# A change to a kernel

A Trainium2 kernel in raw Bass. Each change is traced through the code before it is run; then its result is given, and at the end why.

## The inputs

From the reference program:

~~~python
D_MODEL = 1024
BATCH = 1
SEQ = 512
DEPTH = 1
N_META = 16
CHUNK = 64
N_PAD = CHUNK - N_META
GLA_HEADS = 4
GLA_DK = 128
GLA_DV = 256
GLA_KEY = GLA_HEADS * GLA_DK
GLA_VAL = GLA_HEADS * GLA_DV
GATE_RANK = 16
GATE_TAU = 16.0
SSM_WIDTH = D_MODEL
SSM_GROUP = 16
SSM_GROUPS = SSM_WIDTH // SSM_GROUP
SSM_STATE = 64
D_FF = 4 * D_MODEL
EPS = 1e-6
Q_END = GLA_KEY
K_END = Q_END + GLA_KEY
V_END = K_END + GLA_VAL
R_END = V_END + GLA_VAL
A_END = R_END + GATE_RANK
U_END = A_END + SSM_WIDTH
G1_END = U_END + D_MODEL
IN_WIDTH = G1_END + D_MODEL
N_HEADS = 8
QK_NOPE_DIM = 64
QK_ROPE_DIM = 32
V_HEAD_DIM = 64
Q_LORA_RANK = 384
KV_LORA_RANK = 256
ROPE_BASE = 10000.0
Q_BLOCK = 128
QK_DIM = QK_NOPE_DIM + QK_ROPE_DIM
ATTN_WIDTH = N_HEADS * V_HEAD_DIM
CONV_CHANNELS = 512
CONV_KERNEL = 31
N_GROUPS = 4
EXPERTS_PER_GROUP = 8
TOP_K_IN_GROUP = 2
D_EXPERT = 128
IN_COLS = Q_LORA_RANK + KV_LORA_RANK + QK_ROPE_DIM + 2 * CONV_CHANNELS + 2 * D_MODEL
def setup_inputs(seed=0):
    out = dict(first_inputs(seed))
    for name, value in second_inputs(seed + 1).items():
        if name != "x":
            out[name + "_2"] = value
    return out
def setup_inputs(seed=0):
    import zlib
    import numpy as np
    out = dict(_drawn_inputs(seed))
    spreads = {}
    factors = {'a_re': 8.0,
     'b_re': 3.301,
     'b_im': 3.365,
     'c_re': 3.314,
     'c_im': 3.359,
     'b_glu': 4.515,
     'ada_b_2': 5.447,
     'norm1_g_2': 8.0,
     'norm2_g_2': 8.0,
     'q_norm_g_2': 8.0,
     'w_uq_2': 4.716,
     'kv_norm_g_2': 8.0,
     'conv_b_2': 8.0,
     'conv_ln_g_2': 8.0,
     'conv_ln_b_2': 8.0,
     'router_group_b_2': 8.0,
     'router_expert_b_2': 8.0,
     'final_norm_g_2': 2.754}
    for name, (base, spread) in spreads.items():
        noise = np.random.default_rng([zlib.crc32(name.encode()), seed]).standard_normal(out[name].shape)
        drawn = base * np.exp(spread * noise) if base else spread * noise
        out[name] = __import__('jax').numpy.asarray(drawn.astype(out[name].dtype))
    for name, factor in factors.items():
        out[name] = (out[name] * factor).astype(out[name].dtype)
    return out
~~~

## The kernel

This version passes the check below. Parts that the changes do not touch are left out, as marked.

~~~python
from contextlib import ExitStack
import math
import numpy as np
import concourse.bass as bass
from concourse import mybir
F32 = mybir.dt.float32
I32 = mybir.dt.int32
U32 = mybir.dt.uint32
F32R = mybir.dt.float32r
BF16 = mybir.dt.bfloat16
ALU = mybir.AluOpType
ACT = mybir.ActivationFunctionType
# ... lines 13 to 36 left out
PLAN = ([("k", i) for i in range(2)] + [("v", i) for i in range(4)] + [("q", i) for i in range(2)]
        + [("u", i) for i in range(4)] + [("r", i) for i in range(4)] + [("zg", i) for i in range(4)]
        + [("zs", 0), ("zs", 1)] + [("og", i) for i in range(4)])
for _j in range(4):
    PLAN += [("glua", _j), ("glub", _j)] + ([("zs", _j + 1)] if _j in (1, 2) else [])
PLAN += [("wo", i) for i in range(4)]
_a = 0
for _h in range(2):
    for _i in range(16):
        PLAN.append(("f1", 8 * _h + _i) if _i < 8 else ("f2", 8 * _h + _i - 8))
        if _i % 4 != 3:
            PLAN.append(("ada", _a))
            _a += 1
PLAN += [("cin", i) for i in range(4)] + [("lat", i) for i in range(3)]
PLAN += [("ga", i) for i in range(4)] + [("gc", i) for i in range(4)]
PLAN += [("uq", 0), ("uq", 1), ("kv", 0), ("oa", 0), ("oa", 1), ("oc", 0), ("oc", 1)] + [("wo2", i) for i in range(4)]
NU = len(PLAN)
# ... lines 54 to 66 left out
SPL = [n for n in range(NU) if PLAN[n][0] not in WHOLE]
ORDER = {n: k for k, n in enumerate(SPL)}
UNIT = {p: n for n, p in enumerate(PLAN)}
POOL_LOW = {UNIT[p] for p in [("zg", i) for i in range(4)] + [("zs", 0), ("zs", 1)] + [("cin", 3)]
# ... lines 71 to 88 left out
    def wait_ge(self, sem, value):
        if value > self.met.get(sem.name, 0):
            self.g.wait_ge(sem, value)
            self.met[sem.name] = value
# ... lines 93 to 100 left out
        before = self.tenant.get(i)
# ... lines 102 to 110 left out
    def at(self, *tile):
        return self.banks[self.place[tile]][:, :]
def program(nc, W, wmoe, mcst, vecs, cst, xT, wal, wgu, bc, rw, posr, posc, xslot, yslot, prep, bbar, ushuf, yshuf, out):
    ctx = ExitStack()
    with ctx:
# ... lines 116 to 141 left out
        def at(*name):
            if not counted:
                return values.get(name, (pe_done, 0))
            return values[name]
# ... lines 146 to 207 left out
        X, nrm, Z = tile("x", 4096, 8, 512), tile("norm_tmp", 8192, 4, 512), tile("z", 10240, 8, 512)
        rs, x2 = nrm[:, 3, :], tile("x_square", 36872, 512)
        rx, z4 = small[:, 16:20], small[:, 20:24]
# ... lines 211 to 240 left out
        OHL, OHT = nrm[:, 3, :].rearrange("p (m s) -> p m s", m=4), con("reset")[:, 0:512]
# ... lines 242 to 259 left out
        TK, TC = (slice(0, 256), slice(256, 512)), (slice(0, 2), slice(2, 4))
# ... lines 261 to 295 left out
        def tensor(g):
# ... lines 297 to 343 left out
            halves = [(n, xnh[:, :, lo:hi], xnl[:, :, lo:hi]) for n, (lo, hi) in enumerate(HALVES)]
# ... lines 345 to 347 left out
            for k in range(8):
                p.wait_ge(*at("sq", k))
                mm(ba, ones, sq[:, k % 4, 0:512], k == 0, k == 7)
                mm(bb[:, 0:16], ones, sq[:, k % 4, 512:NT], k == 0, k == 7).then_inc(*p.sig(("ms", 0), ("ms", 1), ("summed", k)))
# ... lines 352 to 355 left out
            for h, (lo, hi) in enumerate(HALVES):
                b = fresh("alow", h)[0:16, 0:hi - lo]
                p.wait_ge(*at("wal"))
                for k in range(8):
                    t = three(b, walh[:, k, :], wall[:, k, :], xnh[:, k, lo:hi], xnl[:, k, lo:hi], k == 0, k == 7)
                t.then_inc(*p.sig(("alow", h)))
                banks.close("alow", h)
            for half in range(2):
                for kg in range(2):
                    n = UNIT["v", 2 * half + kg]
                    wh, wl = weights(n, 4, 2048)
                    p.wait_ge(*at("low", n))
                    for m in range(5):
                        lo, hi = (16 + 128 * m, 144 + 128 * m) if m < 4 else (0, 16)
                        b = fresh("v", half, m) if kg == 0 else banks.at("v", half, m)
                        b = b if m < 4 else b[0:16, :]
                        for k in range(4):
                            t = three(b, xnh[:, 4 * kg + k, lo:hi], xnl[:, 4 * kg + k, lo:hi], wh[:, k, :], wl[:, k, :],
                                      kg == 0 and k == 0, kg == 1 and k == 3)
                        t.then_inc(*p.sig(("v", half, m), ("used", n)))
                        if kg:
                            banks.close("v", half, m)
                if half == 0:
                    p.wait_ge(*at("a_low"))
                    p.wait_ge(wgu_landed, 16)
                    for h in range(4):
                        for z, (lo, hi) in enumerate(HALVES):
                            b = fresh("gate", h, z)[:, 0:hi - lo]
                            mm(b, wgut[0:16, 128 * h:128 * h + 128], alow[0:16, lo:hi], True, True).then_inc(*p.sig(("gate", h, z)))
# ... lines 385 to 528 left out
            def sum_by_token(name, x, k=7, first=0):
                b = fresh(name) if k == first else banks.at(name)
                p.wait_ge(*at(name, "square", k))
                for m in range(4):
                    t = mm(b[:, m:m + 1], x[:, 128 * m:128 * m + 128], ones[:, 0:1], k == first and m == 0, k == 7)
                t.then_inc(*p.sig((name,), (name, "summed", k)))
# ... lines 535 to 543 left out
            def sum_half(name, z, x, first=True, last=True):
                b = fresh(name, z) if first else banks.at(name, z)
                for m in range(2):
                    t = mm(b[:, m:m + 1], x[:, 128 * m:128 * m + 128], ones[:, 0:1], first and m == 0, last)
                t.then_inc(*p.sig((name, z)))
                if last:
                    banks.close(name, z)
            def spread_half(name, z):
                b = fresh(name, "scale", z)
                p.wait_ge(*at("inverse", name, z))
                for m in range(2):
                    t = mm(b[:, 128 * m:128 * m + 128], rt4[:, 2 * z + m:2 * z + m + 1].to_broadcast([128, 128]), ident, True, True)
                t.then_inc(*p.sig((name, "scale", z)))
                banks.close(name, "scale", z)
            def in_halves(name, xh, xl, rows, beside):
                for z in range(2):
                    for i in range(2):
# ... lines 561 to 564 left out
                        for k in range(8):
                            p.wait_ge(*at(rows, k, z))
                            for j in range(2):
                                m = slice(128 * j, 128 * j + 128)
                                t = three(grown[j], wh[:, k, m], wl[:, k, m], xh[:, k, TK[z]], xl[:, k, TK[z]], k == 0, k == 7)
# ... lines 570 to 577 left out
            sum_by_token("mix_post", nrm[:, 2, :], first=7)
# ... lines 579 to 588 left out
            for hf in range(2):
                for i in range(16 - 2 * hf):
                    if i < 8:
                        n = 8 * hf + i
                        linear("f1", n, [(0, hh, hl)], each="h_split", after=column)
                        if (hf, i) == (1, 0):
                            b = fresh("ffn_pre")
                            p.wait_ge(*at("ffn_pre", "x_summed", 7))
                            for m in range(4):
                                t = mm(b[:, m:m + 1], x2[:, 128 * m:128 * m + 128], ones[:, 0:1], m == 0, m == 3)
                            t.then_inc(*p.sig(("ffn_pre",)))
                            banks.close("ffn_pre")
                        if (hf, i) == (1, 7):
                            p.end("end", "f1", "pe")
                    else:
                        c, kg = (i - 8) // 2, (i - 8) % 2
                        n = UNIT["f2", 8 * hf + i - 8]
                        wh, wl = weights(n, 8, 2048)
                        p.wait_ge(*at("low", n))
                        p.wait_ge(*at("f_split", 16 * hf + 8 * kg + 7))
                        for j in range(2):
                            b = fresh("f2", hf, 2 * c + j) if kg == 0 else banks.at("f2", hf, 2 * c + j)
                            for k in range(8):
                                t = three(b, wh[:, k, 128 * j:128 * j + 128], wl[:, k, 128 * j:128 * j + 128],
                                          fh[:, 8 * kg + k, :], fl[:, 8 * kg + k, :], kg == 0 and k == 0, kg == 1 and k == 7)
                                if k == 7:
                                    t.then_inc(*p.sig(("f2", hf, 2 * c + j), ("used", n), ("f_read", hf)))
                                if column:
                                    column(8 * j + k)
                            if kg:
                                banks.close("f2", hf, 2 * c + j)
                    n = UNIT["f1", 8 * hf + i] if i < 8 else UNIT["f2", 8 * hf + i - 8]
                    column = None
                    if PLAN[n + 1][0] == "ada" and PLAN[n + 1][1] % 8 == 7:
                        p.wait_ge(*at("ada_sum", PLAN[n + 1][1]))
                        column = modulation(PLAN[n + 1][1] // 8)
            def row_sum(k, z):
                p.wait_ge(*at("attn_pre", "square", k, z))
                sum_half("attn_pre", z, mt[:, k, TK[z]], k == 0, k == 7)
            for z in range(2):
                for kg in range(2):
                    n = UNIT["f2", 14 + kg]
                    wh, wl = weights(n, 8, 2048)
                    p.wait_ge(*at("low", n))
                    if (z, kg) == (1, 0):
                        p.wait_ge(*at("ada_sum", 23))
                        column = modulation(2)
                    for j in range(2):
                        b = fresh("f2", 1, 6 + j, z) if kg == 0 else banks.at("f2", 1, 6 + j, z)
                        for k in range(8):
                            t = three(b[:, 0:256], wh[:, k, 128 * j:128 * j + 128], wl[:, k, 128 * j:128 * j + 128],
                                      fh[:, 8 * kg + k, TK[z]], fl[:, 8 * kg + k, TK[z]], kg == 0 and k == 0, kg == 1 and k == 7)
                            if k == 7:
# ... lines 642 to 665 stand in the diff
                if (z, i, k) == (0, 1, 7):
                    row_sum(7, 1)
                    spread_half("attn_pre", 1)
            hb = [(0, hh2, hl2)]
            in_halves("cin", hh2, hl2, "h2_split", second_half)
            for i in range(2, 4):
                linear("cin", i, hb)
            for i in range(3):
                linear("lat", i, hb)
                if i == 0:
                    lent["conv"] = banks.take("conv")[1]
            linear("ga", 0, hb)
            sqs = [acc[:, 0, :], acc[:, 1, :], nrm[:, 0, :], nrm[:, 1, :], nrm[:, 2, :]]
            for name, lo, n in (("q_ms", 0, 3), ("kv_ms", 3, 2)):
                b = fresh(name)
                p.wait_ge(*at("lat_square", 4))
                for k in range(lo, lo + n):
                    t = mm(b, ones, sqs[k], k == lo, k == lo + n - 1)
                t.then_inc(*p.sig((name,)))
                banks.close(name)
            for i in range(1, 4):
                linear("ga", i, hb)
            for i in range(4):
                linear("gc", i, hb)
            p.end("end", "gates", "pe")
            for i in range(2):
                p.wait_ge(*at("lat_split", 2))
                linear("uq", i, [(0, qlh, qll)], 3, 1536)
            nkv = UNIT["kv", 0]
            wh, wl = weights(nkv, 2, 2048)
            p.wait_ge(*at("low", nkv))
            p.wait_ge(*at("lat_split", 4))
            for j in range(4):
                b = fresh("kh", j)
                for k in range(2):
                    t = three(b, wh[:, k, 128 * j:128 * j + 128], wl[:, k, 128 * j:128 * j + 128], kvh[:, k, :], kvl[:, k, :], k == 0, k == 1)
                t.then_inc(*p.sig(("kh", j)))
                banks.close("kh", j)
            p.end("end", "heads", "pe")
            def scores(h):
                p.wait_ge(*at("kh_ready"))
                p.wait_ge(*at("nope_ready"))
                p.wait_ge(*at("rope_ready"))
                p.wait_ge(*at("kpe_ready"))
                for m in range(4):
                    b = fresh("s", h, m)
                    mm(b, QH[0:96, h, 128 * m:128 * m + 128], KH[0:96, h, :], True, True).then_inc(*p.sig(("s", h, m), ("scored", h)))
# ... lines 713 to 748 left out
            for pr in range(4):
# ... lines 750 to 754 left out
                if pr == 1:
                    b = fresh("conv_var")
                    p.wait_ge(*at("conv_square"))
                    for c in range(4):
                        t = mm(b, ones, nrm[:, c, :], c == 0, c == 3)
# ... lines 760 to 784 left out
            sum_by_token("moe_pre", nrm[:, 2, :], first=7)
# ... lines 786 to 904 left out
        def scalar(g):
# ... lines 906 to 911 left out
            def next_high(name, i):
                k = ORDER[UNIT[name, i]] + 1
                if k < len(SPL):
                    high(SPL[k])
# ... lines 916 to 932 left out
            for k in range(8):
                a.wait_ge(x_landed[k // 2], 16)
                if k > 3:
                    a.wait_ge(*at("summed", k - 4))
# ... lines 937 to 970 left out
            for h in range(4):
                for z, (lo, hi) in enumerate(HALVES):
                    a.wait_ge(*at("gate", h, z))
                    g.activation(e1[:, h, lo:hi], banks.at("gate", h, z)[:, 0:hi - lo], ACT.Abs, bias=bg[:, h:h + 1]).then_inc(*a.sig(("gate_abs", h, z)))
# ... lines 975 to 1123 left out
            def mixed_high(lo):
                for k in range(lo, lo + 4):
# ... lines 1126 to 1172 left out
            def square(name, k, x):
                if k > 2:
                    a.wait_ge(*at(name, "summed", k - 3))
                g.activation(nrm[:, k % 3, :], x, ACT.Square).then_inc(*a.sig((name, "square", k)))
            def square_half(name, j, z, x):
                a.wait_ge(*(at(name, "added", j - 2, z) if (name, j) in (("mix_post", 6), ("mix_post", 7)) else at(name, "added", j - 2)))
                g.activation(nrm[:, j % 2, TK[z]], x, ACT.Square).then_inc(*a.sig((name, "to_add", j, z)))
            def square_to_add(name, j, x):
                if j > 2:
                    a.wait_ge(*at(name, "added", j - 2))
                g.activation(nrm[:, 2, :] if j == 0 else nrm[:, j % 2, :], x, ACT.Square).then_inc(*a.sig((name, "to_add", j)))
# ... lines 1184 to 1191 left out
            a.wait_ge(*at("end", "glu", "pe"))
            a.wait_ge(*at("end", "glu", "dve"))
            g.activation(cact, vec("c_2"), ACT.Sigmoid).then_inc(*a.sig(("c_sig",)))
            for i in range(4):
                next_high("wo", i)
                if i == 3:
                    root_table()
                for j in (2 * i, 2 * i + 1):
                    b = banks.at("wo", j, 0)
                    a.wait_ge(*at("wo", j, 0))
                    square_to_add("mix_post", j, b)
                    g.activation(Z[:, j, :], b, ACT.Copy).then_inc(*a.sig(("free", "wo", j, 0), ("wo_out", j)))
            root_by_token("mix_post")
            next_high("f1", 0)
            a.wait_ge(*at("end", "wo", "pe"))
            for k in range(8):
                a.wait_ge(*at("ffn_pre", "x", k))
                g.activation(hh[:, k, :], X[:, k, :], ACT.Identity, scale=vec("g_ffn_pre")[:, k:k + 1]).then_inc(*a.sig(("h_high", k)))
            for hf in range(2):
                for i in range(8):
                    if hf or i:
                        next_high("f1", 8 * hf + i)
                    for j in (2 * (8 * hf + i), 2 * (8 * hf + i) + 1):
                        z = j % 2
                        a.wait_ge(*at("relu", j))
                        if hf:
                            a.wait_ge(*at("f_read", 0))
                        g.activation(fh[:, j % 16, :], nrm[:, 2 * z, :], ACT.Square).then_inc(*a.sig(("f_high", j)))
                for i in range(8 - hf):
                    next_high("f2", 8 * hf + i)
                    if i % 2 == 0:
                        continue
                    for j in (i - 1, i):
                        if hf == 0:
                            if j == 0:
                                a.wait_ge(*at("ffn_pre", "x_summed", 7))
                            a.wait_ge(*at("f2", 0, j))
                            g.activation(Z[:, j, :], banks.at("f2", 0, j), ACT.Copy).then_inc(*a.sig(("free", "f2", 0, j), ("f2_half", j)))
                        else:
                            a.wait_ge(*at("f2_out", j))
                            square_to_add("ffn_post", j, Z[:, j, :])
                    if hf and i == 5:
                        root_table()
            def last_square(j, z):
                a.wait_ge(*at("f2_out", j, z))
                square_half("ffn_post", j, z, Z[:, j, TK[z]])
# ... lines 1238 to 1245 stand in the diff
            def h_high(k, z):
                a.wait_ge(*at("h2_value", k, z))
                g.activation(hh2[:, k, TK[z]], mt[:, k, TK[z]], ACT.Identity, bias=ada[0][:, k:k + 1]).then_inc(*a.sig(("h2_high", k, z)))
            def conv_rows(i, z):
                for j in (2 * i, 2 * i + 1):
                    a.wait_ge(*at("cin", j, z))
                    g.activation(CA[:, j, TK[z]], banks.at("cin", j, z)[:, 0:256], ACT.Copy).then_inc(*a.sig(("free", "cin", j, z), ("cin_out", j)))
# ... lines 1253 to 1268 stand in the diff
            root_half("attn_pre", 1)
            for k in range(8):
                h_high(k, 1)
            conv_rows(1, 0)
            next_high("cin", 1)
            conv_rows(0, 1)
            conv_rows(1, 1)
            next_high("cin", 2)
            def conv_gate(i):
                for j in (2 * i, 2 * i + 1):
                    a.wait_ge(*at("cin", j, 0))
                    a.wait_ge(*at("conv_zero"))
                    g.activation(CU[:, j - 4, 30:542], banks.at("cin", j, 0), ACT.Sigmoid).then_inc(*a.sig(("free", "cin", j, 0), ("cin_out", j)))
            a.wait_ge(*at("angles"))
            g.activation(TR[:, 1, :], TR[:, 2, :], ACT.Sin).then_inc(*a.sig(("sin",)))
            g.activation(TR[:, 0, :], TR[:, 2, :], ACT.Abs).then_inc(*a.sig(("cos_abs",)))
            a.wait_ge(*at("cos_angle"))
            g.activation(TR[:, 0, :], TR[:, 0, :], ACT.Sin).then_inc(*a.sig(("cos",)))
            conv_gate(2)
            next_high("cin", 3)
            conv_gate(3)
            for i in range(3):
                next_high("lat", i)
                for j in (2 * i, 2 * i + 1):
                    if j < 5:
                        a.wait_ge(*at("lat", j, 0))
                        g.activation(LAT[:, j, :], banks.at("lat", j, 0), ACT.Copy).then_inc(*a.sig(("free", "lat", j, 0), ("lat_out", j)))
            sqs = [acc[:, 0, :], acc[:, 1, :], nrm[:, 0, :], nrm[:, 1, :], nrm[:, 2, :]]
            for k in range(5):
                a.wait_ge(*at("lat_out", k))
                g.activation(sqs[k], LAT[:, k, :], ACT.Square).then_inc(*a.sig(("lat_square", k)))
            next_high("ga", 0)
            sigmoids("ga", 0, lambda j: GA[:, j, :])
            next_high("ga", 1)
            root(("q_ms",), rs, 384, 512)
            next_high("ga", 2)
            sigmoids("ga", 1, lambda j: GA[:, j, :])
            for name, lo, n, h in (("q_ms", 0, 3, qlh), ("kv_ms", 3, 2, kvh)):
                if lo:
                    next_high("ga", 3)
                    a.wait_ge(*at("lat_value", 2))
                    root((name,), rs, 256, 512)
                    sigmoids("ga", 2, lambda j: GA[:, j, :])
                for k in range(n):
                    a.wait_ge(*at("lat_value", lo + k))
                    g.activation(h[:, k, :], LAT[:, lo + k, :], ACT.Copy).then_inc(*a.sig(("lat_high", lo + k)))
            sigmoids("ga", 3, lambda j: GA[:, j, :])
# ... lines 1316 to 1351 left out
            for h in range(8):
# ... lines 1353 to 1358 left out
                if h == 1:
                    for c in range(4):
                        a.wait_ge(*at("conv_centred", c))
                        g.activation(nrm[:, c, :], CO[:, c, :], ACT.Square).then_inc(*a.sig(("conv_square",)))
# ... lines 1363 to 1369 left out
            for c in range(4):
# ... lines 1371 to 1373 left out
                g.activation(nrm[:, c % 3, :], CO[:, c, :], ACT.Sigmoid).then_inc(*a.sig(("conv_sig", c)))
# ... lines 1375 to 1487 left out
        def low(t, g, n):
            t.wait_ge(*at("high", n))
            hi = wst[:, side(n), 0, :].bitcast(F32)
            g.tensor_tensor(wst[:, side(n), 1, :], ringt[:, n % RING, :], hi, SUB).then_inc(*t.sig(("low", n), ("released", n)))
        def vector(g):
            v = Tally(g, dve_done, values)
            def next_low(name, i):
                k = ORDER[UNIT[name, i]] + 1
                if k < len(SPL) and SPL[k] not in POOL_LOW:
                    low(v, g, SPL[k])
# ... lines 1498 to 1518 left out
            def alow_out():
                for h, (lo, hi) in enumerate(HALVES):
                    v.wait_ge(*at("alow", h))
                    g.tensor_copy(alow[0:16, lo:hi], banks.at("alow", h)[0:16, 0:hi - lo]).then_inc(*v.sig(("free", "alow", h), ("a_low",)))
# ... lines 1523 to 1596 left out
            next_low("k", 0)
# ... lines 1598 to 1616 left out
            next_low("k", 1)
# ... lines 1618 to 1622 left out
            next_low("v", 0)
            for cb in range(4):
                turns(cb)
            next_low("v", 1)
# ... lines 1627 to 1629 left out
            for h in range(4):
                for z, (lo, hi) in enumerate(HALVES):
                    v.wait_ge(*at("gate_abs", h, z))
                    g.tensor_scalar(LA[:, h, lo:hi], banks.at("gate", h, z)[:, 0:hi - lo], bg[:, h:h + 1], 0.0, ADD, ALU.min).then_inc(
                        *v.sig(("free", "gate", h, z)))
            next_low("v", 2)
# ... lines 1636 to 1640 left out
            next_low("v", 3)
# ... lines 1642 to 1679 left out
            next_low("q", 0)
            weights_out(3)
            next_low("q", 1)
# ... lines 1683 to 1720 left out
            next_low("u", 0)
            weights_out(5)
            for h in range(4):
# ... lines 1724 to 1732 left out
                if h < 3:
                    next_low("u", h + 1)
                else:
                    next_low("r", 0)
# ... lines 1737 to 1845 left out
            for cb in range(8):
# ... lines 1847 to 1852 left out
                if cb in (0, 2):
                    next_low("r", 1 + cb // 2)
# ... lines 1855 to 1871 left out
            next_low("zs", 1)
            for i in range(4):
                next_low("og", i)
# ... lines 1875 to 1879 left out
            for i in range(4):
                next_low("glua", i)
# ... lines 1882 to 1886 left out
                next_low("glub", i)
# ... lines 1888 to 1896 left out
                if i in (1, 2):
                    next_low("zs", i + 1)
            v.end("end", "glu", "dve")
            def sums(name, j):
                if j:
                    v.wait_ge(*at(name, "to_add", j))
                    g.tensor_tensor(nrm[:, 2, :], nrm[:, 2, :], nrm[:, j % 2, :], ADD).then_inc(*v.sig((name, "added", j), (name, "square", j)))
                    v.wait_ge(*v.own())
            def sums_half(name, j, z):
                if j:
                    v.wait_ge(*at(name, "to_add", j, z))
                    g.tensor_tensor(nrm[:, 2, TK[z]], nrm[:, 2, TK[z]], nrm[:, j % 2, TK[z]], ADD).then_inc(
                        *v.sig((name, "added", j, z), (name, "square", 7, z)))
                    v.wait_ge(*v.own())
            def inverse_half(name, z, times=None):
                v.wait_ge(*at("root", name, z))
                g.reciprocal(rt4[:, TC[z]], rt4[:, TC[z]]).then_inc(*v.sig(*([] if times is not None else [("inverse", name, z)])))
                if times is not None:
                    v.wait_ge(*v.own())
                    g.tensor_tensor(rt4[:, TC[z]], rt4[:, TC[z]], times[:, TC[z]], MUL).then_inc(*v.sig(("inverse", name, z)))
            def residual_half(name, after, z, gain, then=None, beside=None):
                scale = banks.at(after, "scale", z)[:, 0:256]
                v.wait_ge(*at(after, "scale", z))
                for k in range(10):
                    if k < 8:
# ... lines 1922 to 1926 left out
                        g.scalar_tensor_tensor(out=Z[:, k, TK[z]], in0=Z[:, k, TK[z]], scalar=gain[:, k:k + 1], in1=scale, op0=MUL, op1=MUL).then_inc(
                            *v.sig((name, "z", k, z), ("free", after, "scale", z)))
                        if k % 2 == 0:
                            v.wait_ge(*v.own())
                            g.tensor_tensor(X[:, k, TK[z]], X[:, k, TK[z]], Z[:, k, TK[z]], ADD).then_inc(*v.sig((name, "x", k, z)))
# ... lines 1932 to 1950 left out
                        v.wait_ge(res_landed[1], 16)
                    if k < 8:
                        if name == "ffn_pre":
                            v.wait_ge(*at("wo_out", k))
                        g.scalar_tensor_tensor(out=Z[:, k, :], in0=Z[:, k, :], scalar=gain[:, k:k + 1], in1=scale, op0=MUL, op1=MUL).then_inc(
                            *v.sig((name, "z", k), ("free", after, "scale")))
                        if k % 2 == 0:
                            v.wait_ge(*v.own())
                            g.tensor_tensor(X[:, k, :], X[:, k, :], Z[:, k, :], ADD).then_inc(*v.sig((name, "x", k)))
                    if then and k > 1:
                        then(k - 2)
            def split_h(k):
                if k == 0:
                    v.wait_ge(*at("end", "wo", "pe"))
                v.wait_ge(*at("h_high", k))
                g.scalar_tensor_tensor(out=hl[:, k, :], in0=X[:, k, :], scalar=vec("g_ffn_pre")[:, k:k + 1], in1=hh[:, k, :].bitcast(F32),
                                       op0=MUL, op1=SUB).then_inc(*v.sig(("h_split", k)))
            for i in range(4):
                next_low("wo", i)
                for j in (2 * i, 2 * i + 1):
                    sums("mix_post", j)
            residual("ffn_pre", "mix_post", vec("g_mix_post"), split_h)
            v.wait_ge(*at("c_sig"))
            g.tensor_tensor(cact, cact, vec("c_2"), MUL).then_inc(*v.sig())
            v.wait_ge(*v.own())
            def ada_begin(n):
                q, k = PLAN[n][1] // 8, PLAN[n][1] % 8
                u = ringt[:, n % RING, :]
                v.wait_ge(*landed(n))
                if k == 0:
                    if q:
                        v.wait_ge(*at("ada", q - 1))
                    g.tensor_scalar(adab, u, cact[:, 0:1], None, MUL).then_inc(*v.sig(("released", n)))
                else:
                    v.wait_ge(*at("ada_sum", PLAN[n][1] - 1))
                    g.scalar_tensor_tensor(out=adab, in0=u, scalar=cact[:, k:k + 1], in1=adab, op0=MUL, op1=ADD).then_inc(*v.sig(("released", n)))
                v.end("ada_sum", PLAN[n][1])
            def ada_end(n):
                q = PLAN[n][1] // 8
                v.wait_ge(*at("ada", q))
                g.tensor_tensor(adat[:, 16 * q:16 * q + 16], banks.at("ada", q)[:, 0:16], vec("ada_b_2")[:, 16 * q:16 * q + 16], ADD).then_inc(
                    *v.sig(("free", "ada", q), ("modulation", q)))
            summed = None
            for hf in range(2):
                for i in range(16):
                    n = UNIT["f1", 8 * hf + i] if i < 8 else UNIT["f2", 8 * hf + i - 8]
# ... lines 1997 to 2002 stand in the diff
                        break
                    if hf or i:
                        next_low(*PLAN[n])
                    if i < 8:
                        for j in (2 * (8 * hf + i), 2 * (8 * hf + i) + 1):
                            r, s = nrm[:, 2 * (j % 2), :], nrm[:, 2 * (j % 2) + 1, :]
                            v.wait_ge(*at("f1", j, 0))
                            g.tensor_scalar(r, banks.at("f1", j, 0), 0.0, None, MAX).then_inc(
                                *v.sig(("free", "f1", j, 0), ("relu", j)))
                            v.wait_ge(*v.own())
                            g.tensor_tensor(s, r, r, MUL).then_inc(*v.sig())
                            v.wait_ge(*v.own())
                            v.wait_ge(*at("f_high", j))
                            g.tensor_tensor(fl[:, j % 16, :], s, fh[:, j % 16, :].bitcast(F32), SUB).then_inc(*v.sig(("f_split", j)))
                        if (hf, i) == (1, 1):
                            v.wait_ge(*at("ffn_pre"))
                            g.tensor_scalar(rx, banks.at("ffn_pre")[:, 0:4], 1.0 / 1024, eps, MUL, ADD).then_inc(*v.sig(("free", "ffn_pre")))
                            v.wait_ge(*v.own())
                            g.reciprocal(rx, rx).then_inc(*v.sig())
                    elif i % 2 and hf and i < 15:
                        for j in (i - 9, i - 8):
                            v.wait_ge(*at("f2", 1, j))
                            v.wait_ge(*at("f2_half", j))
                            g.tensor_tensor(Z[:, j, :], Z[:, j, :], banks.at("f2", 1, j), ADD).then_inc(*v.sig(("free", "f2", 1, j), ("f2_out", j)))
                            sums("ffn_post", j)
                    if summed:
                        ada_end(summed)
                        if beside:
                            ada_begin(n + 1)
                    summed = n + 1 if beside and PLAN[n + 1][1] % 8 == 7 else None
            def last_row(j, z):
                v.wait_ge(*at("f2", 1, j, z))
                v.wait_ge(*at("f2_half", j))
                g.tensor_tensor(Z[:, j, TK[z]], Z[:, j, TK[z]], banks.at("f2", 1, j, z)[:, 0:256], ADD).then_inc(
                    *v.sig(("free", "f2", 1, j, z), ("f2_out", j, z)))
            def z_squares(z):
                v.wait_ge(*at("ffn_post", z))
                g.tensor_tensor(z4[:, TC[z]], banks.at("ffn_post", z)[:, 0:2], rx[:, TC[z]], MUL).then_inc(*v.sig(("free", "ffn_post", z)))
                v.wait_ge(*v.own())
                g.tensor_tensor(z4[:, TC[z]], z4[:, TC[z]], rx[:, TC[z]], MUL).then_inc(*v.sig(("z_square", z)))
            def h_value(k, z):
                v.wait_ge(*at("attn_pre", "x", k, z))
                g.scalar_tensor_tensor(out=mt[:, k, TK[z]], in0=X[:, k, TK[z]], scalar=g1[:, k:k + 1], in1=banks.at("attn_pre", "scale", z)[:, 0:256],
                                       op0=MUL, op1=MUL).then_inc(*v.sig(("h2_value", k, z), ("free", "attn_pre", "scale", z)))
            def h_split(k, z):
                v.wait_ge(*at("h2_high", k, z))
                g.scalar_tensor_tensor(out=hl2[:, k, TK[z]], in0=mt[:, k, TK[z]], scalar=ada[0][:, k:k + 1], in1=hh2[:, k, TK[z]].bitcast(F32),
# ... lines 2050 to 2062 stand in the diff
            sums_half("ffn_post", 7, 0)
            z_squares(0)
# ... lines 2065 to 2072 stand in the diff
                v.wait_ge(*v.own())
# ... lines 2074 to 2088 stand in the diff
            h_rows(1)
            next_low("cin", 1)
            v.wait_ge(pos_landed, 32)
            g.tensor_copy(pos_f, pint.bitcast(I32)).then_inc(*v.sig())
            def convolve(c):
                cw = vec("conv_w_2").rearrange("p (c k) -> p c k", k=31)
                v.wait_ge(*at("conv_input", c))
                grown = banks.at("conv")
                if c == 0:
                    v.wait_ge(*at("free", *lent["conv"]))
                for k in range(31):
                    i = CU[:, c, k:k + 512]
                    if k == 0:
                        v.wait_ge(*v.own())
                        g.tensor_scalar(grown, i, cw[:, c, 0:1], vec("conv_b_2")[:, c:c + 1], MUL, ADD).then_inc(*v.sig())
                    else:
                        v.wait_ge(*v.own())
                        o = CO[:, c, :] if k == 30 else grown
                        g.scalar_tensor_tensor(out=o, in0=i, scalar=cw[:, c, k:k + 1], in1=grown, op0=MUL, op1=ADD).then_inc(
                            *v.sig(("convolved",), ("free", "conv")))
            def conv_product(j):
                v.wait_ge(*at("cin_out", j))
                o = CU[:, j - 4, 30:542]
                g.tensor_tensor(o, o, CA[:, j - 4, :], MUL).then_inc(*v.sig(("conv_input", j - 4)))
            def rope(o, b, free):
                v.wait_ge(*v.own())
                g.tensor_tensor(KP[64:96, 0, :], b[64:96, :], TR[64:96, 0, :], MUL).then_inc(*v.sig())
                g.tensor_tensor(KP[64:96, 1, :], b[96:128, :], TR[96:128, 1, :], MUL).then_inc(*v.sig(free))
                v.wait_ge(*v.own())
                g.tensor_tensor(o, KP[64:96, 0, :], KP[64:96, 1, :], ADD).then_inc(*v.sig(("rope_ready",)))
            v.wait_ge(*v.own())
            PR = TR[:, 2, :]
            g.tensor_scalar(PR, pos_f[:, 0:512], con("freq"), None, MUL).then_inc(*v.sig())
            v.wait_ge(*v.own())
            reduce_angle(PR, PR, TR[:, 0, :])
            g.tensor_scalar(PR, PR, PI_IN, -PI_IN, ALU.min, MAX).then_inc(*v.sig(("angles",)))
            v.wait_ge(*at("cos_abs"))
            g.tensor_scalar(TR[:, 0, :], TR[:, 0, :], -1.0, math.pi / 2, MUL, ADD).then_inc(*v.sig(("cos_angle",)))
            v.wait_ge(*at("sin"))
            g.tensor_scalar(TR[:, 1, :], TR[:, 1, :], con("sign"), None, MUL).then_inc(*v.sig(("signed",)))
            for m in range(4):
                g.tensor_scalar(MK[:, m, :], pos_f[:, 0:512], pos_f[:, 512 + m:513 + m], BIG, ALU.is_gt, MUL).then_inc(*v.sig(("pos_read",)))
            conv_product(4)
            conv_product(5)
            convolve(0)
            conv_product(6)
            conv_product(7)
# ... lines 2136 to 2140 left out
            for name, lo, n, dim, h, l, gain in (("q_ms", 0, 3, 384, qlh, qll, "q_norm_g_2"), ("kv_ms", 3, 2, 256, kvh, kvl, "kv_norm_g_2")):
                inverse(rs, "root", name)
                v.wait_ge(*v.own())
                for k in range(n + 1):
                    if k < n:
                        v.wait_ge(*at("lat_out", lo + k))
                        g.scalar_tensor_tensor(out=LAT[:, lo + k, :], in0=LAT[:, lo + k, :], scalar=vec(gain)[:, k:k + 1], in1=rs,
                                               op0=MUL, op1=MUL).then_inc(*v.sig(("lat_value", lo + k)))
                    if k:
                        v.wait_ge(*at("lat_high", lo + k - 1))
                        g.tensor_tensor(l[:, k - 1, :], LAT[:, lo + k - 1, :], h[:, k - 1, :].bitcast(F32), SUB).then_inc(*v.sig(("lat_split", lo + k - 1)))
# ... lines 2152 to 2155 left out
            for i in range(2):
                next_low("uq", i)
# ... lines 2158 to 2165 left out
            next_low("kv", 0)
# ... lines 2167 to 2195 left out
            for pr in range(4):
# ... lines 2197 to 2207 left out
                if pr == 1:
                    next_low("oa", 0)
# ... lines 2210 to 2226 left out
            next_low("oa", 1)
            oa_out(1)
            for i in range(2):
                next_low("oc", i)
# ... lines 2231 to 2238 left out
            for i in range(4):
                if i < 3:
                    next_low("wo2", i)
# ... lines 2242 to 2442 left out
        def gpsimd(g):
            q = Tally(g, pool_done, values)
            def next_low(name, i):
                k = ORDER[UNIT[name, i]] + 1
                if k < len(SPL) and SPL[k] in POOL_LOW:
                    q.wait_ge(*q.own())
                    low(q, g, SPL[k])
# ... lines 2450 to 2495 left out
            next_low("r", 3)
            gate_r(3)
            for i in range(4):
                next_low("zg", i)
            next_low("zs", 0)
# ... lines 2501 to 2505 left out
            def residual_half(name, z):
                for k in (1, 3, 5, 7):
                    q.wait_ge(*at(name, "z", k, z))
                    q.wait_ge(*q.own())
                    g.tensor_tensor(X[:, k, TK[z]], X[:, k, TK[z]], Z[:, k, TK[z]], ADD).then_inc(*q.sig((name, "x", k, z)))
# ... lines 2511 to 2519 left out
            residual_half("attn_pre", 0)
            residual_half("attn_pre", 1)
# ... lines 2522 to 2524 left out
            for name, n in (("cin", 4), ("lat", 3), ("ga", 4), ("gc", 4)):
                for i in range(n):
                    next_low(name, i)
            q.wait_ge(*at("end", "gates", "pe"))
            next_low("uq", 0)
# ... lines 2530 to 2532 left out
            next_low("uq", 1)
            for c in range(4):
                q.wait_ge(*at("conv_sig", c))
                q.wait_ge(*q.own())
                g.tensor_tensor(CO[:, c, :], CO[:, c, :], nrm[:, c % 3, :], MUL).then_inc(*q.sig(("conv_silu", c)))
# ... lines 2538 to 2565 left out
        def sync(g):
# ... lines 2567 to 2571 left out
            def loads(lo, hi):
                for n in range(lo, min(hi, NU)):
# ... lines 2574 to 2628 left out
            loads(UNIT["wo", 0] + RING + 1, UNIT["cin", 0] + RING + 1)
# ... lines 2630 to 2633 left out
            loads(UNIT["cin", 0] + RING + 1, NU)
# ... lines 2635 to 2695 left out
def layout(a):
# ... lines 2697 to 2701 left out
    parts = {
        "u": lay(w[:, 3088:4112][:, turned], 256), "k": lay(w[:, 512:1024], 256), "q": lay(w[:, 0:512], 256),
        "v": np.stack([w[512 * kg:512 * kg + 512, 1024 + 512 * hf:1536 + 512 * hf].reshape(4, 128, 512)
                       .transpose(1, 0, 2).reshape(128, 2048) for hf in range(2) for kg in range(2)]),
# ... lines 2706 to 2717 left out
    parts["cin"] = lay(w[:, 672:1696], 256)
# ... lines 2719 to 2730 left out
    W = np.stack([parts[n][i] for n, i in PLAN])
# ... lines 2732 to 2768 left out
~~~

## The check

Each version is built for the chip and then run in the instruction-level simulator with its race detector on. The run must end, and the outputs must be finite and agree with the reference within bounds. A version can fail by a data race, a semaphore race, a deadlock, NaN or inf, wrong values, a read of memory that it has not written, or a refusal by the build. The simulator fills memory that was never written with NaN and refuses most reads of bytes that still belong to an earlier tile. The race detector takes semaphore waits and drains, with what follows from them, as order. Queue order serves between TensorE's matmuls and transposes, except in the row-tile case below; on another engine it does not order a compute instruction's write after an earlier compute instruction's read, whatever the distance. It also counts as data races, when nothing orders them, two engines on one PSUM bank and 32-partition quadrant, reads included; two matmuls from different row tiles of one tiling mode into one bank and quadrant; and two Pool instructions in which different Q7 cores both read or both write the same 16 partitions, the cores being counted from each operand's start partition. A wait on an engine's compute instruction covers its earlier compute instructions. Most reads of SBUF or PSUM bytes last written under another tensor's name are refused, padding included.

## Change 1, to the kernel above

~~~diff
--- before.py
+++ after.py
@@ -642,24 +642,26 @@
                                 t.then_inc(*p.sig(("f2", 1, 6 + j, z), ("used", n), ("f_read", 1)))
                             if (z, kg) == (1, 0):
                                 column(8 * j + k)
-                            if (z, kg, j) == (1, 1, 1) and k in (3, 5, 7):
-                                row_sum(k // 2 - 1, 0)
+                            if (z, kg, j, k) == (1, 0, 0, 3):
+                                p.wait_ge(*at("ffn_post", "square", 7, 0))
+                                sum_half("ffn_post", 0, nrm[:, 2, TK[0]])
+                            if (z, kg, j) == (1, 1, 0) and k > 1:
+                                row_sum(k - 2, 0)
+                            if (z, kg, j, k) == (1, 1, 1, 1):
+                                row_sum(6, 0)
+                                row_sum(7, 0)
+                            if (z, kg, j, k) == (1, 1, 1, 5):
+                                spread_half("attn_pre", 0)
                         if kg:
                             banks.close("f2", 1, 6 + j, z)
                         if (z, kg, j) == (1, 0, 0):
-                            p.wait_ge(*at("ffn_post", "square", 7, 0))
-                            sum_half("ffn_post", 0, nrm[:, 2, TK[0]])
-                        if (z, kg, j) == (1, 0, 1):
                             spread_half("ffn_post", 0)
             p.end("end", "ffn", "pe")
-            for k in range(3, 8):
-                row_sum(k, 0)
-            spread_half("attn_pre", 0)
             def second_half(z, i, k):
-                if (z, i, k) == (0, 0, 3):
+                if (z, i, k) == (0, 0, 5):
                     p.wait_ge(*at("ffn_post", "square", 7, 1))
                     sum_half("ffn_post", 1, nrm[:, 2, TK[1]])
-                if (z, i, k) == (0, 0, 6):
+                if (z, i, k) == (0, 0, 7):
                     spread_half("ffn_post", 1)
                 if (z, i) == (0, 1) and k:
                     row_sum(k - 1, 1)
@@ -1238,8 +1240,8 @@
             def z_root(z):
                 a.wait_ge(*at("z_square", z))
                 g.activation(rt4[:, TC[z]], z4[:, TC[z]], ACT.Sqrt, scale=1.0 / 1024, bias=eps).then_inc(*a.sig(("root", "ffn_post", z)))
-            def x_squares(z):
-                for k in range(8):
+            def x_squares(z, lo=0, hi=8):
+                for k in range(lo, hi):
                     a.wait_ge(*at("attn_pre", "x", k, z))
                     a.wait_ge(*at("end", "f1", "pe"))
                     g.activation(mt[:, k, TK[z]], X[:, k, TK[z]], ACT.Square).then_inc(*a.sig(("attn_pre", "square", k, z)))
@@ -1253,16 +1255,19 @@
             last_square(6, 0)
             last_square(7, 0)
             z_root(0)
+            x_squares(0, 0, 6)
             next_high("f2", 15)
-            x_squares(0)
-            last_square(6, 1)
+            x_squares(0, 6, 8)
             root_half("attn_pre", 0)
-            next_high("cin", 0)
             for k in range(8):
                 h_high(k, 0)
                 if k == 0:
+                    last_square(6, 1)
+                if k == 1:
+                    next_high("cin", 0)
+                if k == 3:
                     last_square(7, 1)
-                if k == 4:
+                if k == 6:
                     z_root(1)
             x_squares(1)
             conv_rows(0, 0)
@@ -1997,6 +2002,11 @@
                     beside = PLAN[n + 1][0] == "ada"
                     if (hf, i) == (0, 0):
                         next_low(*PLAN[n])
+                    if (hf, i) == (1, 14):
+                        next_low(*PLAN[n])
+                        ada_begin(n + 1)
+                        summed = None
+                        continue
                     if beside and not summed:
                         ada_begin(n + 1)
                     if (hf, i) == (1, 15):
@@ -2050,13 +2060,12 @@
                                        op0=ADD, op1=SUB).then_inc(*v.sig(("h2_split", k, z), ("h2_split", k)))
             def h_rows(z, beside=None):
                 v.wait_ge(*at("attn_pre", "scale", z))
-                for k in range(9):
-                    if k < 8:
-                        h_value(k, z)
-                    if k:
-                        h_split(k - 1, z)
+                for k in range(8):
+                    h_value(k, z)
                     if beside:
                         beside(k)
+                    for j in ((), (0,), (1,), (), (2,), (3,), (4,), (5, 6, 7))[k]:
+                        h_split(j, z)
             last_row(6, 0)
             sums_half("ffn_post", 6, 0)
             last_row(7, 0)
@@ -2065,8 +2074,6 @@
             inverse_half("ffn_post", 0, rx)
             residual_half("attn_pre", "ffn_post", 0, vec("g_ffn_post"))
             ada_end(UNIT["ada", 23])
-            last_row(6, 1)
-            sums_half("ffn_post", 6, 1)
             v.wait_ge(*v.own())
             for gs, name, sc in ((g1, "norm1_g_2", ada[1]), (g2, "norm2_g_2", ada[4])):
                 g.tensor_scalar(gs, sc, 1.0, None, ADD).then_inc(*v.sig())
@@ -2074,15 +2081,19 @@
                 g.tensor_tensor(gs, gs, vec(name), MUL).then_inc(*v.sig())
             next_low("f2", 15)
             inverse_half("attn_pre", 0)
-            last_row(7, 1)
             def between(k):
+                if k == 0:
+                    last_row(6, 1)
                 if k == 1:
+                    sums_half("ffn_post", 6, 1)
+                if k == 3:
+                    last_row(7, 1)
+                if k == 4:
                     sums_half("ffn_post", 7, 1)
-                if k == 4:
+                if k == 7:
                     z_squares(1)
-                if k == 6:
-                    inverse_half("ffn_post", 1, rx)
             h_rows(0, between)
+            inverse_half("ffn_post", 1, rx)
             next_low("cin", 0)
             residual_half("attn_pre", "ffn_post", 1, vec("g_ffn_post"))
             inverse_half("attn_pre", 1)
~~~

### Trace

1. The hunks in diff order.
   - Tensor, f2 tail: `sum_half("ffn_post", 0, …)` moves to (1,0,0,3), and `spread_half("ffn_post", 0)` to the end of (1,0,0). Rows 0 to 5 go to (1,1,0) at k = 2..7, rows 6 and 7 to (1,1,1,1), and `spread_half("attn_pre", 0)` to (1,1,1,5). These touch PSUM tiles and `pe_done`.
   - Tensor, `second_half`: the `ffn_post` 1 sum moves from (0,0,3) to (0,0,5), its spread from (0,0,6) to (0,0,7).
   - Scalar: `x_squares` takes a range and is split round `next_high("f2", 15)`. `last_square(6, 1)`, `next_high("cin", 0)`, `last_square(7, 1)` and `z_root(1)` come after `h_high` 0, 1, 3 and 6.
   - Vector, main loop: trip (1,14) runs `next_low`, then `ada_begin`, then continues.
   - Vector, `h_rows`: the splits follow a table and come after `beside(k)`.
   - Vector, tail: `last_row`, `sums_half` and `z_squares` for half 1 move into `between`, and `inverse_half("ffn_post", 1, rx)` goes after `h_rows(0, between)`.

2. Trip (1,14). Is ada 23 begun once and ended once? `PLAN` puts an ada unit after `_i` = 12, 13, 14 but not 15, so the unit after f2 14 is ada 23. After (1,13) the next unit is ada 22, and 22 % 8 = 6, so `summed` is None and no end is lost. At (1,15) `beside` is false, since cin 0 follows, and the loop breaks. `ada_end(UNIT["ada", 23])` still stands later. `next_low` there makes the low part of f2 15, whose high part comes from `next_high("f2", 14)` at scalar i = 6; neither needs ada 23. Closed.

3. Tensor at (1,0). Does it stop on something that follows it? At k = 3 of j = 0 it waits for `("ffn_post", "square", 7, 0)`, made by `sums_half("ffn_post", 7, 0)`. That needs `last_row(6, 0)` and `last_row(7, 0)`, which read the z = 0 tiles already complete. `z_squares(0)`, `z_root(0)` and `inverse_half("ffn_post", 0, rx)` then feed the spread after j = 0. The vector engine reaches `ada_end` only after `residual_half`, and the sixteen columns finish at (1,0,1,7), past that spread. Closed by that order.

4. Tensor at (1,1). Rows 0 to 5 need `x_squares(0, 0, 6)`, which precedes `next_high("f2", 15)`. If that high part of cin 0 waits for f2 14 to be used up, (1,0) has done so before row 0 is asked for. Rows 6 and 7 follow, then `root_half("attn_pre", 0)`, then on vector `inverse_half("attn_pre", 0)` after `next_low("f2", 15)`. No vector wait on the half-1 f2 tiles precedes that inverse now, because `last_row(6, 1)` and `last_row(7, 1)` moved into `between`. The spread at (1,1,1,5) is therefore fed before f2 (1,7,1) is complete. The bank choice of `fresh` lies in left-out lines, so bank reuse is not judged.

5. Is mt overwritten too early? `h_value(k, 0)` replaces the squares, but `h_rows` first waits for `("attn_pre", "scale", 0)`. The tensor engine signals it after rows 0 to 7. A wait on that later instruction covers the sums. Closed.

6. Now `h_rows(0, between)` against scalar.
   - k = 0: value 0, `last_row(6, 1)`, no split. Scalar: `h_high(0, 0)`, then `last_square(6, 1)`.
   - k = 1: value 1, `sums_half(6, 1)` is met by that square; split 0.
   - k = 2: value 2; split 1.
   - k = 3: value 3, `last_row(7, 1)`, met as the tensor engine finishes (1,1,1).
   - k = 4: value 4. `sums_half(7, 1)` needs `last_square(7, 1)`, behind `h_high` 3 and `next_high("cin", 0)`, both able to proceed. Then split 2.
   - k = 5: value 5, split 3. k = 6: value 6, split 4.
   - k = 7: value 7, then `beside(7)`, that is `z_squares(1)`, and only after it splits 5, 6 and 7.
   Every split occurs once, so the table is complete; its place relative to `z_squares(1)` remains open.

7. What does `z_squares(1)` wait for? Its first line is `v.wait_ge(*at("ffn_post", z))` with z = 1. The only producer is `sum_half("ffn_post", 1, nrm[:, 2, TK[1]])`, whose last matmul signs `(name, z)`. That call now stands under `(z, i, k) == (0, 0, 5)` in `second_half`, run from `in_halves("cin", hh2, hl2, "h2_split", second_half)`.

8. Where is the tensor engine at that call? In `in_halves` the k loop opens with `p.wait_ge(*at(rows, k, z))`, with `rows` = "h2_split". The call to `beside` itself is in left-out lines, but `second_half` receives k and is therefore called inside that loop, whose first statement is the wait. At z = 0, i = 0, trips 0 to 4 pass on splits 0 to 4. Trip 5 waits for `("h2_split", 5, 0)` before anything else, the sum included.

9. Who makes `("h2_split", 5, 0)`? Only `h_split(5, 0)`, in the vector stream at k = 7 after `beside(k)`. So vector stands at `z_squares(1)` waiting for the tensor engine's sum, while the tensor engine stands at trip 5 waiting for a split that vector issues after `z_squares(1)`. Could another increment satisfy either wait? The split's value is a vector tally count past the one `z_squares(1)` will carry, and vector makes no increment while it waits. The sum's value counts tensor instructions behind the blocked wait. Neither can be met otherwise. The overview page of the Trainium skill gives each engine one instruction stream, synchronised with the others only by semaphores, so neither stream steps round its wait.

10. Did the old positions avoid this? Old `between(4)` ran `z_squares(1)` after split 3, and the old sum sat at trip 3, which needs only split 3. With the sum at trip 5 and only splits 0 to 4 issued beforehand, the margin is gone.

11. The remaining places. `z_root(1)` on scalar follows `h_high(6, 0)` and waits for `z_square` 1, so it stands too; `h_high(7, 0)` and `x_squares(1)` stand behind it. `inverse_half("ffn_post", 1, rx)` after `h_rows` and the spread at (0,0,7) lie beyond the stall and are never reached. No unordered access was found in the moved code before it.

12. Weighing. The wait cycle of steps 7 to 9 is fixed by program order on two engines, so it holds on every schedule. The moves earlier in the stream close on their waits. The forecast is a hang in the first cin unit: tensor at trip 5, vector at `z_squares(1)`, scalar behind them.

Verdict before the run: it deadlocks (chance of passing: 3 in 100).

### Result

The version deadlocked.

~~~text
DeadlockException: Deadlock detected!
simulate(): machine quiescent with 60 timeline(s) still parked — deadlock:
  core 0 I-11696: parked on SemWait { wait: SyncWait { sync_type: semaphore, id: 100, ant_name: Some("pe_done"), wait_mode: sem_ge_imm, wait_value: Some(316), wait_reg: None }, receive_overhead_ns: 7 }
  core 0 I-13191: parked on SemWait { wait: SyncWait { sync_type: semaphore, id: 102, ant_name: Some("dve_done"), wait_mode: sem_ge_imm, wait_value: Some(872), wait_reg: None }, receive_overhead_ns: 8 }
  core 0 I-13899: parked on SemWait { wait: SyncWait { sync_type: semaphore, id: 102, ant_name: Some("dve_done"), wait_mode: sem_ge_imm, wait_value: Some(898), wait_reg: None }, receive_overhead_ns: 0 }
[cut]
~~~

## Trying a fix

Steps 7 to 9 found it. The cut message names no engine; the wait for pe_done 316 is likely `z_squares(1)`, and dve_done 872 and 898 likely later waiters. A repair must issue split 5 before `z_squares(1)`; moving it to k = 6 keeps the tensor move.

~~~diff
--- before.py
+++ after.py
@@ -2065,5 +2065,5 @@
                     if beside:
                         beside(k)
-                    for j in ((), (0,), (1,), (), (2,), (3,), (4,), (5, 6, 7))[k]:
+                    for j in ((), (0,), (1,), (), (2,), (3,), (4, 5), (6, 7))[k]:
                         h_split(j, z)
             last_row(6, 0)
~~~

Split 5 needs only `h_high(5, 0)`, which precedes `z_root(1)` on scalar, so trip 5 passes and the sum feeds `z_squares(1)`. Split 7 stays after it, because `h_high(7, 0)` stands behind `z_root(1)`. Each split still occurs once. The hang may have hidden a race: `spread_half("attn_pre", 0)` now precedes the last f2 matmuls, and the placement of `hh2` is left out. Bank choice is also unseen. Chance of passing: 75 in 100.

The patched version passed the check.

The run confirms that issuing split 5 before `z_squares(1)` ends the hang; the patched version was not run on a chip. The patch cures the order and keeps the sum at trip 5. It gives up only the place of split 5 after `beside(7)`. The "must" of the try is too strong: moving the sum to trip 4, which needs only split 4, would also do by the code. The owners given to 316, 872 and 898 rest on left-out lines and stay unproven. No race showed over the parts that the try left open, the earlier spread, the placement of `hh2` and the bank choice.

## Why change 1 failed

The rule that decides the case: a signal that one engine's next step waits for must be issued before its producer's engine stops on the answer to that step. It comes from the code's semaphore waits. Before the change the sum stood at trip 3 and `z_squares(1)` followed split 3, so the order held. The Trainium skill's page on debugging hangs lists an unsatisfiable set of waits as a cause of hangs, so a chip would hang too.

The trace in hindsight. The forecast was right. Step 9 decided it, joining step 7's producer of `("ffn_post", 1)` to step 8's wait at trip 5; steps 7 to 9 hold. Step 1 is inexact: `sums_half("ffn_post", 7, 1)` and `z_squares(1)` already stood in `between`, at k = 1 and k = 4, and the change moves them later in it, to k = 4 and k = 7. Step 8 leans on the left-out call of `second_half`, though the printed wait opens the k loop. Step 4 rested on an "If" about the left-out `high` and set bank reuse aside. The patched version keeps those parts and passed, so the check raises no objection to them there.

To carry over. When work is moved on two engines at once, list for each wait which signals its own engine has yet to issue, and check that the producer on the other engine, with the loop wait in front of it, needs none of them.
